# A change to a kernel

A Trainium2 kernel in Tile. Each change is traced through the code before it is run; then its result is given, and at the end why.

## The inputs

From the reference program:

~~~python
D_MODEL = 1024
BATCH = 1
SEQ = 1024
DEPTH = 1
D_MIX = D_MODEL
D_SGU = D_MIX // 2
SGU_GROUPS = 4
SGU_GROUP_DIM = D_SGU // SGU_GROUPS
CHUNK = 128
N_HEADS = 8
HEAD_DIM = (D_MIX - D_SGU) // N_HEADS
N_KV_HEADS = 2
GQA_GROUP = N_HEADS // N_KV_HEADS
ROT_DIM = HEAD_DIM // 4
ROPE_THETA = 500000.0
IDX_HEADS = 8
IDX_DIM = 64
TOPK_MAX = 256
Q_BLOCK = 128
D_FF = 4 * D_MODEL
EPS = 1e-6
COL_SIZES = (D_SGU, D_SGU,
             N_HEADS * HEAD_DIM,
             N_KV_HEADS * HEAD_DIM,
             N_KV_HEADS * HEAD_DIM,
             IDX_HEADS * IDX_DIM,
             IDX_DIM,
             IDX_HEADS)
D_IN = sum(COL_SIZES)
_first_inputs = first_inputs
_narrow_inputs = first_inputs
RWKV_WIDTH = D_MODEL // 2
RWKV_HEAD = 64
RWKV_HEADS = RWKV_WIDTH // RWKV_HEAD
DECAY_LORA = 64
AAA_LORA = 64
GATE_LORA = 128
LNX_EPS = 64e-5
DECAY_SCALE = math.exp(-0.5)
SSM_WIDTH = D_MODEL // 2
SSM_GROUP = 16
SSM_GROUPS = SSM_WIDTH // SSM_GROUP
SSM_STATE = 64
def setup_inputs(seed=0):
    out = dict(first_inputs(seed))
    for name, value in second_inputs(seed + 1).items():
        if name != "x":
            out[name + "_2"] = value
    return out
def setup_inputs(seed=0):
    import zlib
    import numpy as np
    out = dict(_drawn_inputs(seed))
    spreads = {}
    factors = {}
    for name, (base, spread) in spreads.items():
        noise = np.random.default_rng([zlib.crc32(name.encode()), seed]).standard_normal(out[name].shape)
        drawn = base * np.exp(spread * noise) if base else spread * noise
        out[name] = __import__('jax').numpy.asarray(drawn.astype(out[name].dtype))
    for name, factor in factors.items():
        out[name] = (out[name] * factor).astype(out[name].dtype)
    return out
~~~

## The kernel

This version passes the check below. Parts that the changes do not touch are left out, as marked.

~~~python
import math
from contextlib import ExitStack
from itertools import zip_longest
import concourse.bass as bass
import concourse.tile as tile
from concourse import mybir
F32 = mybir.dt.float32
F32R = mybir.dt.float32r
I32 = mybir.dt.int32
F16 = mybir.dt.float16
U8 = mybir.dt.uint8
AF = mybir.ActivationFunctionType
OP = mybir.AluOpType
AX = mybir.AxisListType
PSUM = bass.MemoryType.PSUM
# ... lines 16 to 19 left out
P = 128
# ... lines 21 to 29 left out
class Kernel:
    def __init__(self, ctx, tc, I, out):
        self.ctx, self.tc, self.nc, self.I, self.out = ctx, tc, tc.nc, I, out
# ... lines 33 to 41 left out
    def split(self, hi, lo, src, engine=None):
        with self.urgent():
            self.nc.scalar.copy(hi, src)
# ... lines 45 to 92 left out
    def stage_cols(self, t, name, rows, queue):
        nc = self.nc
        r = 0
        for key, row in rows:
# ... lines 97 to 102 left out
        nc.scalar.copy(c, ps[:, :r])
        r = 0
        for key, row in rows:
# ... lines 106 to 110 left out
        row = self.rowp.tile([P, D], F32, name="row")
# ... lines 112 to 120 left out
    def expand(self, row, cols):
        nc = self.nc
        for a in range(2):
            ps = self.mm.tile([P, 512], F32, name="mm")
            for b in range(4):
                nc.tensor.matmul(ps[:, b * P:(b + 1) * P], cols[:, 4 * a + b:4 * a + b + 1].to_broadcast([P, P]),
                                 self.ident, start=True, stop=True)
            nc.scalar.copy(row[:, a * 512:(a + 1) * 512], ps)
    def token_major(self, w, kt, c0, n, aT, in_turn=False, before=iter(())):
        pss = [self.mm.tile([P, 512], F32, name="mm") for j in range(4)]
        def part(j, k, b):
            t = slice(j * P, (j + 1) * P)
# ... lines 133 to 172 left out
        nc, I = self.nc, self.I
# ... lines 174 to 207 left out
    def norm_T(self, rows, scale, bias=None, psums=("mm", "mm"), early=0, stops=(4,)):
# ... lines 209 to 222 left out
        for kt in range(8):
# ... lines 224 to 235 left out
            with self.urgent():
                if kt % 2 == 0:
                    nc.scalar.activation(f, ps, AF.Identity, scale=scale[:, kt:kt + 1], bias=bias[:, kt:kt + 1])
                    nc.scalar.copy(hi, f)
                    nc.vector.tensor_tensor(lo, f, hi.bitcast(F32), op=OP.subtract)
                else:
                    nc.vector.tensor_scalar(f, ps, scale[:, kt:kt + 1], bias[:, kt:kt + 1], op0=OP.mult, op1=OP.add)
                    nc.scalar.copy(hi, f)
                    nc.gpsimd.tensor_tensor(lo, f, hi.bitcast(F32), op=OP.subtract)
        yield ts
    def scaled_rows(self, tiles, src=None, rstd=None, out=None, scalar=False):
# ... lines 247 to 265 left out
                    c = self.rowp.tile([P, D], F32, name="row")
# ... lines 267 to 278 left out
        nc, I = self.nc, self.I
# ... lines 280 to 285 left out
        I = self.I
# ... lines 287 to 290 left out
        I = self.I
# ... lines 292 to 300 left out
    def rope_setup(self, tmp):
        nc, I = self.nc, self.I
# ... lines 303 to 305 left out
        pf = tmp.tile([8, P], F32, name="posf")
        nc.vector.tensor_copy(pf, pi)
        ps = self.tp.tile([P, 512], F32, name="tp")
        nc.tensor.transpose(ps[:, :8], pf, self.ident[:8, :8])
        posc = tmp.tile([P, 8], F32, name="posc")
        nc.scalar.copy(posc, ps[:, :8])
# ... lines 312 to 360 left out
        for j, name, add in ((2, "G1", 0.0), (3, None, 0.0), (4, "s2", 1.0), (5, "G2", 0.0)):
# ... lines 362 to 364 left out
    def mod_cols(self, name, m, add, c=slice(0, 8)):
# ... lines 366 to 368 left out
    def gain_part(self, k0, k1, ps):
        for _ in self.ada_part(1, k0, k1, ps):
            pass
        c = slice(k0, k1)
        self.mod_cols("s1", self.col["ada"][:, 8:16][:, c], 1.0, c)
    def sgu_setup(self, pool):
        nc, I = self.nc, self.I
# ... lines 376 to 383 left out
        nc.vector.tensor_tensor(v[:, 1], v[:, 0], lower[:, None, :].to_broadcast([P, 4, P]), op=OP.mult)
# ... lines 385 to 387 left out
        nc.scalar.copy(self.wsT.rearrange("p g s -> p (g s)"), ps)
        self.gv = pool.tile([P, 512], F32, name="gv")
        self.bcast_rows(self.gv, I["g_sgu_v"][0], 512)
    def proj(self, h, xn, name, before=iter(())):
# ... lines 392 to 396 left out
    def proj_out(self, h, name, pss):
# ... lines 398 to 410 left out
        for j in range(4):
# ... lines 412 to 414 left out
            if name == "q":
                nc.scalar.copy(qk[:, :512], ps)
                self.rope(tt, qk, 0, 8)
            elif name == "kvq":
                nc.scalar.copy(qk[:, 0:128], ps[:, 0:128])
                nc.scalar.copy(qk[:, 128:384], ps[:, 256:512])
                nc.scalar.copy(qk[:, 384:512], ps[:, 128:256])
                nc.sync.dma_start(self.v_d[tt], qk[:, 384:512])
                self.rope(tt, qk, 512, 6)
            else:
                nc.scalar.copy(qk[:, :320], ps[:, :320])
                nc.scalar.activation(self.wi[:, tt, :], ps[:, 320:328], AF.Copy, scale=8 ** -0.5)
                self.rope(tt, qk, 896, 5)
    def rope(self, tt, qk, c0, nh):
# ... lines 429 to 431 left out
        c = self.cos[:, tt, None].to_broadcast([P, nh, 2, 8])
        t = self.ropep.tile([P, 8, 2, 8], F32, name="rope")[:, :nh]
        for a in range(2):
            s = self.sin[:, tt, a, None, :].to_broadcast([P, nh, 8])
# ... lines 436 to 439 left out
    def sgu(self, h, zv, zu):
        nc = self.nc
        groups = [slice(g * P, (g + 1) * P) for g in range(4)]
# ... lines 443 to 465 left out
    def ki_stack(self, tts):
        nc = self.nc
        for tt in tts:
# ... lines 469 to 471 left out
            nc.scalar.copy(hl[:, 0:64], src[:, :64])
            nc.scalar.copy(hl[:, 64:128], src[:, :64])
# ... lines 474 to 478 left out
            nc.scalar.copy(self.kiT[:, :, tt // 4, tt % 4 * P:tt % 4 * P + P],
                           ps[:, :256].rearrange("p (a t) -> p a t", a=2))
    def kv_stack(self, tts):
        nc = self.nc
        for tt in tts:
# ... lines 484 to 489 left out
            nc.scalar.copy(h4[:, :, 0, 0, :], k3)
            nc.scalar.copy(h4[:, :, 0, 1, :], k3)
# ... lines 492 to 499 left out
            nc.scalar.copy(vhl[:, :, 0:64], v3)
            nc.gpsimd.tensor_tensor(vhl[:, :, 64:128], v3, vhl[:, :, 0:64].bitcast(F32), op=OP.subtract)
    def q_parts(self, tt, c0):
# ... lines 503 to 506 left out
        for a in range(2):
# ... lines 508 to 510 left out
            nc.scalar.copy(h4[:, :, 0, :], s3)
# ... lines 512 to 522 left out
    def index_score(self, tt):
# ... lines 524 to 527 left out
        if tt >= 2:
            q = self.q_stack(self.q_parts(tt, 640))
            for b in range((n + 511) // 512):
                w = min(512, n - b * 512)
                s = slice(b * 512, b * 512 + w)
# ... lines 533 to 554 left out
        V = self.nc.vector
# ... lines 556 to 564 left out
        V.tensor_scalar(t, cnt, 256.0, 1.0, op0=OP.is_ge, op1=OP.subtract)
# ... lines 566 to 574 left out
        before = count(thr, OP.is_gt)[0]
# ... lines 576 to 605 left out
    def attend_scores(self, tt, hp, q):
# ... lines 607 to 613 left out
        for h in (2 * hp, 2 * hp + 1):
# ... lines 615 to 617 left out
            for b in range(nb):
                s = slice(b * wk, (b + 1) * wk)
# ... lines 620 to 635 left out
    def attend_out(self, tt, hp, ps_, ybT):
# ... lines 637 to 640 left out
        for s0 in range(0, tt + 1, 2):
# ... lines 642 to 646 left out
            nc.scalar.copy(t[:, 0, :w], ps[:, :w])
# ... lines 648 to 653 left out
        nc.scalar.copy(t[0:64, :256], o[64:128, :])
        for g in range(2):
            s = slice(g * P, (g + 1) * P)
# ... lines 657 to 664 left out
        nc.scalar.copy(self.ssb[tt // 4][:, tt % 4:tt % 4 + 1], ps[:, 0:1])
# ... lines 666 to 669 left out
            t = self.rowp.tile([P, D], F32, name="row")
# ... lines 671 to 682 left out
    def mix_in(self, h, mT, ybT):
# ... lines 684 to 686 left out
        pr = getattr(self, name).tile([P, 512], F32, name=name)
        for j in range(4):
            nc.tensor.matmul(pr[:, j * P:(j + 1) * P], rb[:, j:j + 1].to_broadcast([P, P]), self.ident, start=True,
                             stop=True)
        for k in range(4):
            t = self.hT.tile([P, 2, 512], F32R, name="hT")
            f = self.sm.tile([P, 520], F32, name="sm")[:, :512]
            nc.vector.scalar_tensor_tensor(f, ybT[k], self.gob[:, k:k + 1], pr, op0=OP.mult, op1=OP.mult)
            with self.urgent():
                nc.scalar.copy(t[:, 0], f)
# ... lines 697 to 718 left out
    def residual(self, h, G, os, ss, src, sums=True):
# ... lines 720 to 736 left out
    def ffn(self, hT, w_up, w_down, blocks=range(8), acc=None, gain=None, weave=None, spare=None):
        nc = self.nc
        add = acc is not None
        acc = acc or []
        ss = G = None
        for fb in blocks:
# ... lines 743 to 758 left out
            def down(cb, jj):
                pss = [self.mm.tile([P, 512], F32, name="mm") for j in range(2)]
                for ks in ((0, 1, 2), (3,)):
                    for j in range(2):
                        t = slice((jj + j) * P, (jj + j + 1) * P)
                        for k in ks:
                            self.mm3(pss[j], (fT[k][0][:, t], fT[k][1][:, t]), ws[cb][k], k == 0, k == 3)
                for j in range(2):
# ... lines 767 to 769 left out
                    with self.urgent():
                        if fb == 0 and not add:
                            nc.scalar.copy(d, pss[j])
# ... lines 773 to 822 left out
        nc, I, tc = self.nc, self.I, self.tc
# ... lines 824 to 841 left out
                    rows = [self.rowp.tile([P, D], F32, name="row") for j in range(3)]
# ... lines 843 to 893 left out
                    rows = [self.rowp.tile([P, D], F32, name="row") for j in range(3)]
# ... lines 895 to 950 left out
        after = self.ffn(hT, I["w_ff1"][0], I["w_ff2"][0], gain="G2", weave=self.s5_steps(0))
# ... lines 952 to 971 left out
        after = self.ffn(hA, *w, range(7, 8), os, gain="nf")
# ... lines 973 to 1002 left out
    def in2_out(self, h, f, ps):
        nc = self.nc
        z = self.sm.tile([P, 520], F32, name="sm")
        if f < 14:
            zz = self.sm.tile([P, 520], F32, name="sm")[:, :512]
            nc.vector.tensor_copy(z[:, 0:1], self.carry[:, f:f + 1])
            nc.scalar.copy(z[:, 1:513], ps)
            nc.vector.tensor_copy(self.carry[:, f:f + 1], z[:, 512:513])
            nc.vector.tensor_tensor(zz, z[:, 0:512], ps, op=OP.subtract)
            nc.vector.scalar_tensor_tensor(zz, zz, self.mu[:, f:f + 1], ps, op0=OP.mult, op1=OP.add)
            nc.sync.dma_start(self.z_d[h][f // 4][:, f % 4, :], zz)
        elif f < 18:
            nc.scalar.copy(z[:, :512].rearrange("p (s n) -> p s n", s=8),
                           ps.rearrange("p (n s) -> p s n", s=8))
            nc.sync.dma_start(self.u_d[h][(f - 14) * P:(f - 13) * P], z[:, :512])
        else:
            nc.scalar.activation(z[:, :512], ps, AF.Sigmoid)
            nc.sync.dma_start(self.gate_d[f - 18][h], z[:, :512])
    def rwkv_setup(self):
        nc, I = self.nc, self.I
        c = self.rkc = self.pool("rkc")
        self.stp = self.pool("stp", 2)
        self.lora = c.tile([P, 512], F32, name="lora")
        nc.sync.dma_start(self.lora[0:64], I["w_decay_up_2"][0])
        nc.sync.dma_start(self.lora[64:128], I["w_aaa_up_2"][0])
        self.wgu = c.tile([P, 512], F32, name="wgu")
        nc.sync.dma_start(self.wgu, I["w_gate_up_2"][0])
        self.reset = c.tile([P, P], F32, name="reset")
        nc.vector.memset(self.reset, 1.0)
        nc.vector.memset(self.reset.rearrange("p (c t) -> p c t", t=64)[:, :, 0:1], 0.0)
        self.mask2 = c.tile([P, 2, 64], F32, name="mask2")
        nc.gpsimd.memset(self.mask2, 1.0)
        for ch in range(2):
            q = self.mask2[64 * ch:64 * ch + 64]
            for m in range(2):
                nc.gpsimd.affine_select(q[:, m, :], q[:, m, :], pattern=[[1, 64]],
                                        compare_op=OP.is_gt if m == 0 else OP.is_ge, fill=0.0, base=0,
                                        channel_multiplier=-1)
        self.ind = c.tile([P, 4, 8], F32, name="ind")
        nc.gpsimd.memset(self.ind, 0.0)
        self.blk = c.tile([P, P], F32, name="blk")
        nc.gpsimd.memset(self.blk, 0.0)
        for e in range(2):
            r = slice(64 * e, 64 * e + 64)
            nc.gpsimd.memset(self.blk[r, r], 1.0)
            for kt in range(4):
                nc.gpsimd.memset(self.ind[r, kt, 2 * kt + e:2 * kt + e + 1], 1.0)
        self.eye2 = c.tile([P, 64], F32, name="eye2")
        nc.vector.tensor_copy(self.eye2[0:64], self.ident[0:64, 0:64])
        nc.vector.tensor_copy(self.eye2[64:128], self.ident[64:128, 64:128])
        self.eye32 = c.tile([P, 8, 32], F32, name="eye32")
        nc.gpsimd.memset(self.eye32, 0.0)
        for g in range(4):
            nc.gpsimd.affine_select(self.eye32[32 * g:32 * g + 32], self.eye32[32 * g:32 * g + 32],
                                    pattern=[[-4, 8], [1, 32]], compare_op=OP.not_equal, fill=-1.0, base=-g,
                                    channel_multiplier=0)
        self.state = self.stp.tile([P, 4, 64], F32, name="state")
        nc.vector.memset(self.state, 0.0)
        self.lt_d = [self.dram.tile([32, 32, 32], F32, name=f"lt_d{t}") for t in range(8)]
        self.tt_d = [self.dram.tile([32, 8, 4, 32], F32, name=f"tt_d{t}") for t in range(8)]
    def rwkv_pools(self, st):
        self.rk = self.pool("rk", st=st)
        self.ew = self.pool("ew", 4, st=st)
        self.TT = self.rk.tile([P, 8, P], F32, name="TT")
        self.nc.vector.memset(self.TT, 0.0)
        self.TI = self.rk.tile([P, 8, 32], F32, name="TI")
        self.nc.vector.memset(self.TI, 0.0)
    def rwkv(self, tt):
        nc = self.nc
        rk = self.rk
        h, tok = tt // 4, slice(tt % 4 * P, tt % 4 * P + P)
        C = math.exp(-0.5)
        V = nc.vector
        def big(name):
            return rk.tile([P, 4, P], F32, name=name)
        def ew():
            return self.ew.tile([P, 4, P], F32, name="ew")
        def flat(t):
            return t.rearrange("p k t -> p (k t)")
        def heads(t):
            return flat(t).rearrange("p (h d) -> p h d", h=8)
        def ps512():
            return self.tp.tile([P, 512], F32, name="tp")
        def k4(t):
            return t.rearrange("p (k t) -> p k t", k=4)
        def bc(col):
            return col[:, :, None].to_broadcast([P, 4, P])
        zr, zk, zv = big("zr"), big("zk"), big("zv")
        zw = rk.tile([P, 2, P], F32, name="zw")
        for g, dst in ((3, zw), (1, zk), (0, zr)):
            nc.sync.dma_start(dst, self.z_d[h][g][:, :, tok])
        for c in range(2):
            nc.sync.dma_start(zv[:, :, 64 - 64 * c:128 - 64 * c],
                              self.z_d[h][2][:, :, tok.start + 64 * c:tok.start + 64 * c + 64])
        nc.scalar.activation(zw[0:64, 0, :], zw[0:64, 0, :], AF.Tanh)
        nc.scalar.activation(zw[:, 1, :], zw[:, 1, :], AF.Sigmoid)
        pw, pa = ps512(), ps512()
        for kt in range(4):
            f = slice(kt * P, kt * P + P)
            nc.tensor.matmul(pw[:, f], self.lora[0:64, f], zw[0:64, 0, :], start=True, stop=True)
            nc.tensor.matmul(pa[:, f], self.lora[64:128, f], zw[64:128, 0, :], start=True, stop=True)
        sg, a = big("sg"), big("a")
        for kt in range(4):
            f = slice(kt * P, kt * P + P)
            nc.scalar.activation(sg[:, kt, :], pw[:, f], AF.Sigmoid, bias=self.w0[:, kt:kt + 1])
        for kt in range(4):
            f = slice(kt * P, kt * P + P)
            nc.scalar.activation(a[:, kt, :], pa[:, f], AF.Sigmoid, bias=self.a0[:, kt:kt + 1])
        A, Ai = big("A"), big("Ai")
        for kt in range(4):
            V.tensor_tensor_scan(A[:, kt, :], self.reset, sg[:, kt, :], 0.0, op0=OP.mult, op1=OP.add)
        V.tensor_tensor(sg, A, sg, op=OP.subtract)
        nc.scalar.activation(sg, sg, AF.Exp, scale=-C)
        nc.scalar.activation(Ai, A, AF.Exp, scale=C)
        nc.scalar.activation(A, A, AF.Exp, scale=-C)
        Ae = rk.tile([P, 4, 2], F32, name="Ae")
        V.tensor_copy(Ae, A.rearrange("p k (c t) -> p k c t", c=2)[:, :, :, 63])
        kk, sq = big("kk"), ew()
        V.tensor_tensor(kk, zk, bc(self.k_k), op=OP.mult)
        nc.scalar.activation(sq, kk, AF.Square)
        pss = ps512()
        for kt in range(4):
            nc.tensor.matmul(pss[:, :8], sq[:, kt, :], self.ind[:, kt, :], start=(kt == 0), stop=(kt == 3))
        inv = rk.tile([P, 8], F32, name="inv")
        V.tensor_scalar(inv, pss[:, :8], 1e-24, None, op0=OP.max)
        nc.gpsimd.tensor_tensor(inv, inv, self.mhalf[:, :8], op=OP.pow)
        pi = ps512()
        for i in range(8):
            nc.tensor.matmul(pi[64 * (i % 2):64 * (i % 2) + 64, i // 2 * P:i // 2 * P + P],
                             inv[:, i:i + 1].to_broadcast([P, 64]), self.ident, start=True, stop=True)
        V.tensor_tensor(kk, kk, k4(pi), op=OP.mult)
        PR = rk.tile([P, 2, 4, P], F32, name="PR")
        V.tensor_tensor(PR[:, 0], kk, sg, op=OP.mult)
        V.tensor_tensor(kk, kk, a, op=OP.mult)
        BK = rk.tile([P, 4, 4, 64], F32, name="BK")
        def c2(t):
            return t.rearrange("p k (c t) -> p k c t", c=2)
        V.tensor_tensor(BK[:, :, 0::3], c2(kk), c2(Ai), op=OP.mult)
        V.scalar_tensor_tensor(a, a, -1.0, bc(self.k_a), op0=OP.add, op1=OP.mult)
        V.scalar_tensor_tensor(a, a, 1.0, zk, op0=OP.add, op1=OP.mult)
        V.tensor_tensor(BK[:, :, 1:3], c2(a), c2(Ai), op=OP.mult)
        V.tensor_tensor(PR[:, 1], zr, A, op=OP.mult)
        MM = rk.tile([P, 8, 2, 2, 64], F32, name="MM")
        for hh in range(0, 8, 2):
            for e in range(2):
                r = slice(64 * e, 64 * e + 64)
                ps = ps512()[:, :256].rearrange("p (c a i) -> p c a i", c=2, a=2)
                for c in range(2):
                    nc.tensor.matmul(ps[:, c], BK[r, hh // 2, 2 * c:2 * c + 2, :].rearrange("p x t -> p (x t)"),
                                     PR[r, :, hh // 2, 64 * c:64 * c + 64], start=True, stop=True)
                V.tensor_tensor(MM[:, hh + e], ps, self.mask2[:, None].to_broadcast([P, 2, 2, 64]), op=OP.mult)
        lt = rk.tile([P, 8, 32], F32, name="ltc")
        for b in range(4):
            r = slice(32 * b, 32 * b + 32)
            V.tensor_copy(lt[r], MM[r, :, b // 2, 0, 32 * (b % 2):32 * (b % 2) + 32])
        for b in range(4):
            nc.sync.dma_start(self.lt_d[tt][8 * b:8 * b + 8].rearrange("h j i -> j h i"), lt[32 * b:32 * b + 32])
        L = rk.tile([P, 32, 32], F32, name="L")
        nc.sync.dma_start(L, self.lt_d[tt].rearrange("b j i -> b (j i)")[None].to_broadcast([4, 32, 1024]))
        PQ = rk.tile([P, 8, 2, 64], F32, name="PQ")
        XV = rk.tile([P, 2, 8, 64], F32, name="XV")
        TBK = rk.tile([P, 2, 512], F32, name="TBK")
        ps = ps512()
        for kt in range(4):
            self.transpose(ps[:, kt * P:kt * P + P], PR[:, 0, kt, :])
        V.tensor_copy(PQ[:, :, 0, :], ps.rearrange("p (h d) -> p h d", h=8))
        ps = ps512()
        for kt in range(4):
            self.transpose(ps[:, kt * P:kt * P + P], zv[:, kt, :])
        for c in range(2):
            r = slice(64 - 64 * c, 128 - 64 * c)
            nc.scalar.copy(XV[r, c], ps[r].rearrange("p (h d) -> p h d", h=8))
        for c in range(2):
            ps = ps512()
            for kt in range(4):
                self.transpose(ps[:, kt * P:kt * P + P],
                               BK[:, kt, 2 * c:2 * c + 2, :].rearrange("p x t -> p (x t)"))
            nc.scalar.copy(TBK[:, c], ps)
        pq = ps512()
        for c in range(2):
            r = slice(64 - 64 * c, 128 - 64 * c)
            for i in range(8):
                nc.tensor.matmul(pq[64 * c:64 * c + 64, i * 64:i * 64 + 64], MM[r, i, c, 0, :], XV[r, c, i, :],
                                 start=True, stop=True)
        nc.scalar.copy(PQ[:, :, 1, :], pq.rearrange("p (h d) -> p h d", h=8))
        pg, pb = ps512(), ps512()
        G1, W = big("G1"), big("W")
        for kt in range(4):
            f = slice(kt * P, kt * P + P)
            nc.tensor.matmul(pg[:, f], self.wgu[:, f], zw[:, 1, :], start=True, stop=True)
        V.tensor_tensor(zr, zr, bc(self.r_k), op=OP.mult)
        V.tensor_tensor(zr, zr, a, op=OP.mult)
        nc.tensor.matmul(pb, self.blk, flat(zr), start=True, stop=True)
        for c in range(2):
            V.tensor_tensor(c2(W)[:, :, c], c2(k4(pb))[:, :, c], c2(zv)[:, :, 1 - c], op=OP.mult)
        V.tensor_tensor(W, W, bc(self.lnb), op=OP.add)
        V.tensor_tensor(W, W, k4(pg), op=OP.mult)
        V.tensor_tensor(G1, k4(pg), bc(self.lnw), op=OP.mult)
        T = rk.tile([P, 8, 32], F32, name="T")
        tmp = rk.tile([P, 8, 32], F32, name="Ttmp")
        nc.gpsimd.tensor_copy(T, self.eye32)
        for j in range(31):
            n = j // 4 + 1
            w = 31 - j
            V.tensor_tensor(tmp[:, :n, :w], L[:, j:j + 1, j + 1:].to_broadcast([P, n, w]),
                            T[:, :n, j:j + 1].to_broadcast([P, n, w]), op=OP.mult)
            V.tensor_tensor(T[:, :n, j + 1:], T[:, :n, j + 1:], tmp[:, :n, :w], op=OP.subtract)
        for cg in range(4):
            nc.sync.dma_start(self.tt_d[tt][:, :, cg, :], T[32 * cg:32 * cg + 32])
        TT, TI = self.TT, self.TI
        for c in range(2):
            nc.gpsimd.memset(TT[64 * c:64 * c + 32, :, 64 * c + 32:64 * c + 64], 0.0)
        for r in range(4):
            nc.sync.dma_start(TT[32 * r:32 * r + 32, :, 32 * r:32 * r + 32],
                              self.tt_d[tt][8 * r:8 * r + 8].rearrange("h m g i -> (m g) h i"))
        for c in range(2):
            r = slice(64 * c, 64 * c + 32)
            V.transpose(TI[r], TT[r, :, 64 * c:64 * c + 32])
        pz = ps512()
        for c in range(2):
            q = slice(64 * c, 64 * c + 64)
            for i in range(8):
                nc.tensor.matmul(pz[q, i * 32:i * 32 + 32], MM[q, i, c, 0, :], TI[q, i, :], start=True, stop=True)
        Z = rk.tile([P, 8, 32], F32, name="Z")
        nc.scalar.copy(Z, pz[:, :256].rearrange("p (h j) -> p h j", h=8))
        po = ps512()
        for c in range(2):
            q, r = slice(64 * c, 64 * c + 64), slice(64 * c, 64 * c + 32)
            for i in range(8):
                nc.tensor.matmul(po[r, i * 32:i * 32 + 32], Z[q, i, :], TT[q, i, 64 * c + 32:64 * c + 64], start=True,
                                 stop=True)
        for c in range(2):
            r = slice(64 * c, 64 * c + 32)
            nc.scalar.copy(TT[r, :, 64 * c + 32:64 * c + 64], po[r, :256].rearrange("p (h i) -> p h i", h=8))
        X = rk.tile([P, 8, 64], F32, name="X")
        for hg in range(2):
            hs = slice(4 * hg, 4 * hg + 4)
            px = ps512()
            for hh in range(4):
                nc.tensor.matmul(px[:, hh * P:hh * P + P], TT[:, 4 * hg + hh, :],
                                 PQ[:, 4 * hg + hh].rearrange("p a d -> p (a d)"), start=True, stop=True)
            px = px.rearrange("p (h a d) -> p h a d", h=4, a=2)
            V.tensor_copy(X[:, hs], px[:, :, 0, :])
            for c in range(2):
# ... lines 1247 to 1279 stand in the diff
            for i in range(8):
                r = slice(64 * (i % 2), 64 * (i % 2) + 64)
                nc.tensor.matmul(pst[r, i // 2 * 64:i // 2 * 64 + 64], FT[r, i // 2, q], self.state[r, i // 2, :],
                                 start=True, stop=True)
            new = self.stp.tile([P, 4, 64], F32, name="state")
            V.tensor_tensor(new, pst[:, :256].rearrange("p (k d) -> p k d", k=4), HC[:, :, q], op=OP.add)
            V.tensor_tensor(new, new, Ae[:, :, c:c + 1].to_broadcast([P, 4, 64]), op=OP.mult)
            self.state = new
        yt, y2t = ew(), ew()
        y, y2 = heads(yt), heads(y2t)
        mu = rk.tile([P, 8], F32, name="mu8")
        py = [t[:, :256].rearrange("p (h d) -> p h d", h=4) for t in py]
        for e in range(2):
            V.tensor_reduce(mu[:, e::2], py[e], axis=AX.X, op=OP.add)
        V.tensor_scalar(mu, mu, 1.0 / 64, None, op0=OP.mult)
        for e in range(2):
            V.tensor_tensor(y[:, e::2, :], py[e], mu[:, e::2, None].to_broadcast([P, 4, 64]), op=OP.subtract)
        nc.scalar.activation(y2, y, AF.Square)
        var = rk.tile([P, 8], F32, name="var8")
        V.tensor_reduce(var, y2, axis=AX.X, op=OP.add)
        r = self.rstd(var, 8, 1.0 / 64, 64e-5, rk)
        V.tensor_tensor(y, y, r[:, :, None].to_broadcast([P, 8, 64]), op=OP.mult)
        po = ps512()
        for kt in range(4):
            self.transpose(po[:, kt * P:kt * P + P], yt[:, kt, :])
        V.tensor_tensor(G1, k4(po), G1, op=OP.mult)
        V.tensor_tensor(G1, G1, W, op=OP.add)
        nc.sync.dma_start(self.y_d[h][:, :, tok], G1)
    def s5_setup_steps(self):
        with ExitStack() as st:
            yield from self.s5_setup(st)
    def s5_setup(self, st):
        nc, I, tc = self.nc, self.I, self.tc
        V, G = nc.vector, nc.gpsimd
        d = self.dram
        self.in_d = d.tile([P, 16, 2, P], F32, name="in_d")
        self.toep_d = d.tile([P, 32, P], F32, name="toep_d")
        self.out_d = d.tile([P, 32, P], F32, name="out_d")
        self.rot_d = d.tile([P, 2, 16, 64], F32, name="rot_d")
        p = st.enter_context(tc.tile_pool(name="s5c", bufs=1))
        w = st.enter_context(tc.tile_pool(name="s5w", bufs=2))
        rows = p.tile([16, 2, P], F32, name="rows")
        ldt = p.tile([16, 2], F32, name="ldt")
        for x, n in ((0, "a_re_2"), (1, "a_im_2")):
            nc.sync.dma_start(rows[:, x], I[n][0].rearrange("(q e) s -> q (e s)", e=2))
        nc.sync.dma_start(ldt, I["log_dt_2"][0].rearrange("(q e) -> q e", e=2))
        rdt = p.tile([16, 2, 64], F32, name="rows_dt")
        V.tensor_copy(rdt, ldt[:, :, None].to_broadcast([16, 2, 64]))
        src = self.sm.tile([P, 520], F32, name="sm")[:, :512].rearrange("p (x a e s) -> p x a e s", x=2, a=2, e=2)
        for x, n in ((0, "c_re_2"), (1, "c_im_2")):
            for a in range(2):
                v = I[n][0][16 * a:16 * a + 16].rearrange("(q e) c s -> e q c s", e=2)
                for e in range(2):
                    nc.sync.dma_start(src[:, x, a, e, :], v[e])
        yield
        ps = self.mm.tile([P, 512], F32, name="mm")
        for i, r in enumerate((rows[:, 0], rows[:, 1], rdt.rearrange("q e s -> q (e s)"))):
            nc.tensor.transpose(ps[:, 16 * i:16 * i + 16], r, self.ident[:16, :16])
        cols = p.tile([P, 3, 16], F32, name="cols")
        nc.scalar.copy(cols.rearrange("p i q -> p (i q)"), ps[:, :48])
        are, aim, dt = (cols[:, i] for i in range(3))
        ps = self.mm.tile([P, 512], F32, name="mm")
        for i in range(4):
            self.transpose(ps[:, i * P:i * P + P], src[:, i // 2, i % 2].rearrange("p e s -> p (e s)"))
        ct = p.tile([P, 2, 16, 16], F32, name="ct")
        nc.scalar.copy(ct.rearrange("p x q c -> p (x q c)"), ps)
        nc.scalar.activation(dt, dt, AF.Exp)
        V.tensor_scalar(are, are, -1e-4, None, op0=OP.min)
        t0, t1, mag, ang, co, si = (p.tile([P, 16], F32, name=n) for n in ("t0", "t1", "mag", "ang", "co", "si"))
        V.tensor_tensor(t0, dt, are, op=OP.mult)
        nc.scalar.activation(mag, t0, AF.Exp)
        V.tensor_tensor(ang, dt, aim, op=OP.mult)
        self.sincos(si, ang, 0.0, p, "s5s")
        self.sincos(co, ang, 0.25, p, "s5c")
        pw = p.tile([P, 2, 9, 16], F32, name="pw")
        V.memset(pw[:, 0, 0, :], 1.0)
        V.memset(pw[:, 1, 0, :], 0.0)
        V.tensor_tensor(pw[:, 0, 1, :], mag, co, op=OP.mult)
        V.tensor_tensor(pw[:, 1, 1, :], mag, si, op=OP.mult)
        for l in range(2, 9):
# ... lines 1360 to 1367 left out
        V.tensor_tensor(t0, mag, mag, op=OP.mult)
        V.tensor_tensor(t0, t0, t0, op=OP.mult)
        V.tensor_tensor(self.rho, t0, t0, op=OP.mult)
        V.tensor_scalar(ang, ang, 8.0, None, op0=OP.mult)
# ... lines 1372 to 1376 left out
        for l in range(6):
            k = 1 << l
            a, b = w.tile([P, 16, 32], F32, name="cma")[:, :, :k], w.tile([P, 16, 32], F32, name="cmb")[:, :, :k]
            er, ei = (rot[x][:, :, k - 1:k].to_broadcast([P, 16, k]) for x in range(2))
# ... lines 1381 to 1390 left out
        V.tensor_tensor(t0, are, are, op=OP.mult)
        V.tensor_tensor(t1, aim, aim, op=OP.mult)
        V.tensor_tensor(den, t0, t1, op=OP.add)
        V.reciprocal(den, den)
        V.tensor_scalar(nr, pw[:, 0, 1, :], -1.0, None, op0=OP.add)
        V.tensor_tensor(t0, nr, are, op=OP.mult)
        V.tensor_tensor(t1, pw[:, 1, 1, :], aim, op=OP.mult)
        V.tensor_tensor(cr, t0, t1, op=OP.add)
        V.tensor_tensor(cr, cr, den, op=OP.mult)
        V.tensor_tensor(t0, pw[:, 1, 1, :], are, op=OP.mult)
        V.tensor_tensor(t1, nr, aim, op=OP.mult)
        V.tensor_tensor(ci, t0, t1, op=OP.subtract)
        V.tensor_tensor(ci, ci, den, op=OP.mult)
        def cmul(xr, xi, br, bi, or_, oi, neg_i=False):
            shape = [P, 16, 16]
            xr = xr[:, :, None].to_broadcast(shape)
            xi = xi[:, :, None].to_broadcast(shape)
# ... lines 1408 to 1430 left out
        for e in range(2):
            r = slice(64 * e, 64 * e + 64)
# ... lines 1433 to 1450 left out
        for s in range(8):
# ... lines 1452 to 1454 left out
            for a in range(4):
                nc.scalar.copy(big[a][:, :, s * 16:s * 16 + 16],
# ... lines 1457 to 1460 left out
        for a in range(4):
            IN = self.hT.tile([P, 8, P], F32, name="hT")
            for i in range(2):
# ... lines 1464 to 1466 left out
                nc.scalar.copy(IN[:, 4 * i:4 * i + 4, :], ps.rearrange("p (b s) -> p b s", b=4))
# ... lines 1468 to 1474 left out
    def s5_pools(self, st):
# ... lines 1476 to 1483 left out
        nc.vector.tensor_copy(self.decay[:, :, 1:], self.rho[:, :, None].to_broadcast([P, 16, 64]))
# ... lines 1485 to 1493 left out
    def s5(self, h):
        nc = self.nc
        V = nc.vector
        X = self.xs5
        if h:
            V.tensor_copy(X[:, :, :, 0], self.s5last)
        else:
            V.memset(X[:, :, :, 0], 0.0)
# ... lines 1502 to 1505 left out
        for kt in range(4):
            IN = self.s5_w(self.in_d[:, 4 * kt:4 * kt + 4].rearrange("p q x s -> p (q x) s"))
            ps = self.tp.tile([P, 512], F32, name="tp").rearrange("p (x q n) -> p x q n", x=2, q=4)
            for q in range(4):
                for x in range(2):
                    for e in range(2):
                        r = slice(64 * e, 64 * e + 64)
                        nc.tensor.matmul(ps[r, x, q, :], IN[:, 2 * q + x, r], u[:, 8 * kt + 2 * q + e, :], start=True,
                                         stop=True)
            for x in range(2):
                nc.scalar.copy(X[:, x, 4 * kt:4 * kt + 4, 1:65], ps[:, x])
        co, si = self.rot[:, 0], self.rot[:, 1]
        t0, t1 = self.s5t[:, 0], self.s5t[:, 1]
        xr, xi = X[:, 0, :, 1:], X[:, 1, :, 1:]
# ... lines 1520 to 1527 left out
        for x in range(2):
            f = X[:, x].rearrange("p q n -> p (q n)")
            V.tensor_tensor_scan(f, self.decay.rearrange("p q n -> p (q n)"), f, 0.0, op0=OP.mult, op1=OP.add)
        rotate(OP.subtract, OP.add)
        if h == 0:
            self.s5last = self.consts.tile([P, 2, 16], F32, name="s5last")
            V.tensor_copy(self.s5last, X[:, :, :, 64])
        Xs = self.s5t.rearrange("p a q n -> p (a q) n")
        for e in range(2):
            for x in range(2):
                src, dst = X[64 * e:64 * e + 64, x, :, 0:64], Xs[64 * x:64 * x + 64, e::2, :]
                if e == x:
                    nc.gpsimd.tensor_copy(dst, src)
                else:
                    nc.scalar.copy(dst, src)
# ... lines 1543 to 1561 left out
    def merge_in(self, h):
        nc = self.nc
        y5, yr = [], []
        with ExitStack() as st:
            yin = self.pool("yin", 4, st=st)
            for k in range(4):
# ... lines 1568 to 1572 left out
                nc.scalar.copy(t4[:, 0], fp)
# ... lines 1574 to 1582 left out
    def merge(self, h, y5, yr):
        nc, I = self.nc, self.I
        sb = []
        for db in range(4):
            wa = self.load_w(I["w_glu_2"][0], 0, 4, db * 256, 256)
            wb = self.load_w(I["w_glu_2"][0], 0, 4, D + db * 256, 256)
            for m in range(2):
                d = db * 2 + m
                ms = slice(m * P, m * P + P)
# ... lines 1592 to 1606 left out
        for db in range(4):
            wp = self.load_w(I["w_rwkv_proj_2"][0], 0, 4, db * 256, 256)
            for m in range(2):
                d = db * 2 + m
                ms = slice(m * P, m * P + P)
# ... lines 1612 to 1642 left out
    I = {k: nc.dram_tensor(k, v.shape, mybir.dt.from_np(v.dtype), kind="ExternalInput").ap() for k, v in arrays.items()}
# ... lines 1644 to 1648 left out
~~~

## The check

Each version is built for the chip and then run in the instruction-level simulator with its race detector on. The run must end, and the outputs must be finite and agree with the reference within bounds. A version can fail by a data race, a semaphore race, a deadlock, NaN or inf, wrong values, a read of memory that it has not written, or a refusal by the build. The simulator fills memory that was never written with NaN and refuses most reads of bytes that still belong to an earlier tile. Tile gives a tile its slot at its first write; tiles of one tag take their slots in the order in which the code first writes them, while other ready work may be reordered; a deadlock over slots is found when the kernel is built. The race detector takes semaphore waits and drains, with what follows from them, as order. Queue order serves between TensorE's matmuls and transposes, except in the row-tile case below; on another engine it does not order a compute instruction's write after an earlier compute instruction's read, whatever the distance. It also counts as data races, when nothing orders them, two engines on one PSUM bank and 32-partition quadrant, reads included; two matmuls from different row tiles of one tiling mode into one bank and quadrant; and two Pool instructions in which different Q7 cores both read or both write the same 16 partitions, the cores being counted from each operand's start partition. A wait on an engine's compute instruction covers its earlier compute instructions. Most reads of SBUF or PSUM bytes last written under another tensor's name are refused, padding included.

## Change 1, to the kernel above

~~~diff
--- before.py
+++ after.py
@@ -1247,33 +1247,41 @@
                 q = slice(64 * c, 64 * c + 64)
                 nc.scalar.copy(XV[q, c, hs], px[q, :, 1, :])
         RT, FT, HC = ew(), ew(), ew()
-        for c in range(2):
-            q = slice(64 * c, 64 * c + 64)
-            pr = ps512()[:, :256]
+        def pair(i):
+            return slice(64 * (i % 2), 64 * (i % 2) + 64), slice(i // 2 * 64, i // 2 * 64 + 64)
+        chunks = [(c, slice(64 * c, 64 * c + 64)) for c in range(2)]
+        pr = ps512().rearrange("p (c x) -> p c x", c=2)
+        for c, q in chunks:
             for i in range(8):
-                r = slice(64 * (i % 2), 64 * (i % 2) + 64)
-                nc.tensor.matmul(pr[r, i // 2 * 64:i // 2 * 64 + 64], X[q, i, :], MM[q, i, c, 1, :], start=True,
-                                 stop=True)
-            V.tensor_tensor(RT[:, :, q], pr.rearrange("p (k t) -> p k t", k=4), PR[:, 1, :, q], op=OP.add)
-        for c in range(2):
-            q = slice(64 * c, 64 * c + 64)
-            pf, ph = ps512(), ps512()
+                r, o = pair(i)
+                nc.tensor.matmul(pr[r, c, o], X[q, i, :], MM[q, i, c, 1, :], start=True, stop=True)
+        for c, q in chunks:
+            V.tensor_tensor(RT[:, :, q], pr[:, c].rearrange("p (k t) -> p k t", k=4), PR[:, 1, :, q], op=OP.add)
+        pf = ps512().rearrange("p (c x) -> p c x", c=2)
+        for c, q in chunks:
             for i in range(8):
-                r, hc = slice(64 * (i % 2), 64 * (i % 2) + 64), slice(i * 64, i * 64 + 64)
-                o = slice(i // 2 * 64, i // 2 * 64 + 64)
-                nc.tensor.matmul(pf[r, o], X[q, i, :], TBK[q, c, hc], start=True, stop=True)
-                nc.tensor.matmul(ph[r, o], TBK[:, c, hc], XV[:, c, i, :], start=True, stop=True)
-            V.tensor_tensor(FT[:, :, q], pf[:, :256].rearrange("p (k d) -> p k d", d=64),
+                r, o = pair(i)
+                nc.tensor.matmul(pf[r, c, o], X[q, i, :], TBK[q, c, i * 64:i * 64 + 64], start=True, stop=True)
+        for c, q in chunks:
+            V.tensor_tensor(FT[:, :, q], pf[:, c].rearrange("p (k d) -> p k d", d=64),
                             self.eye2[:, None, :].to_broadcast([P, 4, 64]), op=OP.add)
-            nc.scalar.copy(HC[:, :, q], ph[:, :256].rearrange("p (k d) -> p k d", d=64))
+        ph = ps512().rearrange("p (c x) -> p c x", c=2)
+        for c, q in chunks:
+            for i in range(8):
+                r, o = pair(i)
+                nc.tensor.matmul(ph[r, c, o], TBK[:, c, i * 64:i * 64 + 64], XV[:, c, i, :], start=True, stop=True)
+        for c, q in chunks:
+            nc.scalar.copy(HC[:, :, q], ph[:, c].rearrange("p (k d) -> p k d", d=64))
         py = [ps512(), ps512()]
-        for c in range(2):
-            q = slice(64 * c, 64 * c + 64)
+        for c, q in chunks:
             for i in range(8):
-                r = slice(64 * (i % 2), 64 * (i % 2) + 64)
-                o = py[i % 2][q, i // 2 * 64:i // 2 * 64 + 64]
-                nc.tensor.matmul(o, MM[:, i, c, 1, :], XV[:, c, i, :], start=True, stop=False)
-                nc.tensor.matmul(o, RT[r, i // 2, q], self.state[r, i // 2, :], start=False, stop=True)
+                nc.tensor.matmul(py[i % 2][q, pair(i)[1]], MM[:, i, c, 1, :], XV[:, c, i, :], start=(i < 2), stop=False,
+                                 skip_group_check=True)
+        for c, q in chunks:
+            for i in range(8):
+                r, o = pair(i)
+                nc.tensor.matmul(py[i % 2][q, o], RT[r, i // 2, q], self.state[r, i // 2, :], start=False, stop=True,
+                                 skip_group_check=True)
             if tt == 7 and c == 1:
                 break
             pst = ps512()
~~~

### Trace

1. The diff is one hunk in `rwkv`, with five parts.
- `pair(i)` and `chunks` are new helpers: `r` = partitions 64·(i%2)..+64, `o` = columns 64·(i//2)..+64, `q` = partitions 64c..64c+64.
- `pr`: two PSUM tiles of tag `tp` (one per c) become one tile viewed [128, 2, 256]. All 16 matmuls come first, then the two adds into `RT`.
- `pf`: the same merge, two `tp` tiles into one, then the two adds into `FT`.
- `ph`: the same merge, in a loop of its own, then the two ScalarE copies into `HC`.
- `py`: the `MM`×`XV` matmuls for both chunks move ahead of the state loop with `start=(i < 2)`. The `RT`×`self.state` matmuls stay in the loop with `start=False`. Both get `skip_group_check=True`.

2. Shapes and space. `ps512()` is [128, 512] fp32, 2048 bytes a partition, one bank. `pr[r, c, o]` is [64, 64] at columns 256c + 64·(i//2). For c=0, i=0 that is partitions 0-63, columns 0-63. For c=0, i=5 it is partitions 64-127, columns 128-191. For c=1, i=7 it is partitions 64-127, columns 448-511, inside the bank. `pr[:, c]` is 256 wide and splits as k=4, t=64, which matches `RT[:, :, q]`. `pf[:, c]` and `ph[:, c]` split as d=64, k=4. Each block is written once: 8 values of i give 2 partition halves × 4 column blocks per c. The `tp` tiles of this stretch fall from 6 to 3 before `py`, and no SBUF tile is added. Operands keep their engines: VectorE reads one PSUM input and one SBUF input, ScalarE reads PSUM.

3. Do the `pr` matmuls of the two chunks come from one row tile? The line is `nc.tensor.matmul(pr[r, c, o], X[q, i, :], MM[q, i, c, 1, :], start=True, stop=True)`. The Trainium skill, "TensorE: Matmul & The Clock Gate", states that the row of the tile position is the partition at which `lhsT` and `rhs` start in SBUF, and the column is the partition at which the output starts in PSUM. Both operands are sliced by `q`, so K=64 and M=64 on every trip.
- c=0, i=0: row 0, column 0, quadrants 0-1.
- c=0, i=1: row 0, column 64, quadrants 2-3.
- c=0, i=6 and i=7: row 0, quadrants 0-1 and 2-3.
- c=1, i=0: row 64, column 0, quadrants 0-1.
- c=1, i=1: row 64, column 64, quadrants 2-3.
- c=1, i=7: row 64, quadrants 2-3.

The output partitions follow i%2 and not c. So row tile 0 and row tile 64, of the same 64×64 tiling mode, both write quadrants 0-1 and both write quadrants 2-3 of one tile.

4. What kept them apart before, and what is left? The old loop called `pr = ps512()[:, :256]` inside `for c in range(2)`, so each row tile had its own tile. Those were either two banks, or one slot reused only after VectorE had read it, which is a semaphore wait. Now `pr = ps512().rearrange(...)` stands outside the loop, and all 16 matmuls target one bank. The Trainium skill, "PSUM — Partial Sum Buffer", states that different row tiles cannot access one bank at the same time, that software has to synchronise them, and that disjoint columns in the same bank and quadrant still collide. Tile gives two TensorE instructions queue order only, and the check does not accept queue order across these row tiles.

5. Does some wait on the c=1 matmuls imply completion of the c=0 matmuls? The c=1, i=0 matmul reads `X[64:128, 0, :]` and `MM[64:128, 0, 1, 1, :]`. `X` is written by `V.tensor_copy(X[:, hs], px[:, :, 0, :])` and `MM` by the masked `V.tensor_tensor(MM[:, hh + e], ...)`. Both producers precede every `pr` matmul and depend on none of them. The only readers of `pr` are the two `RT` adds, which now come after all 16 matmuls in program order, so no write-after-read wait falls between c=0 and c=1. The columns differ (0-255 against 256-511), so the two groups share no bytes either. No printed line puts a wait or drain between c=0, i=6 and c=1, i=0 on quadrants 0-1. This is a bank conflict across row tiles, present from tt=0 and independent of the data.

6. `pf`. `nc.tensor.matmul(pf[r, c, o], X[q, i, :], TBK[q, c, i * 64:i * 64 + 64], ...)` has the same pattern: rows from `q`, output partitions from i%2, one tile for both c. The interleaved `ph` matmuls and the per-chunk allocation are gone. The same conflict occurs here, later than in `pr`.

7. `ph`. `TBK[:, c, ...]` and `XV[:, c, i, :]` span 128 partitions, so K=128 and the row is 0 on all 16 trips. Queue order serves. Every matmul has `start=True, stop=True` on its own columns, so clearing the bits loses nothing. The only reader is ScalarE, after all writes. This merge is sound.

8. `py`, first loop. For c=0, i=0 starts `py[0]` on partitions 0-63 and i=1 starts `py[1]`. Each start clears the written-bits of its bank in quadrants 0-1. Then i=2, 4, 6 write columns 64-127, 128-191, 192-255 of `py[0]` with clear bits and overwrite. For c=1 the starts at i=0 and i=1 clear quadrants 2-3 only, and the bits of chunk 0 stay set. This is the form with one start per bank and quadrant and disjoint columns.

9. `py`, second loop. `RT[r, i // 2, q]` and `self.state[r, i // 2, :]` start at partition 64·(i%2), and the target is `py[i % 2]`. Row tile 0 writes only `py[0]` and row tile 64 only `py[1]`. The bits are set from step 8, so each matmul adds once. `pst` is a separate `tp` tile, and two live tiles do not share a bank, so its starts leave the `py` bits alone. For c=1 `self.state` is the `new` of c=0, as before. At tt=7 the `break` comes after the c=1 matmuls. `py[0]`, `py[1]` and `pst` are live together as in the old code, so slot demand does not rise. The definition of `skip_group_check` is not printed, and the verdict does not rest on it.

10. Reads of unwritten bytes. `XV[q, c]` is written by the `px` copies for both `hs`, and the other half `XV[64-64c:128-64c, c]` by the earlier transpose copy, all ahead of the moved matmuls. `MM` is written in full. `RT`, `FT` and `HC` receive both column halves `q`. The `py` readers take `[:, :256]`, which step 8 covers in full.

11. Weighing. Shapes, values, written-bits and slots hold in steps 2 and 7 to 10. The fault of steps 3 to 5 is structural and met on every schedule: row tiles 0 and 64 write one bank and quadrant of `pr` with nothing but queue order between them. The `pf` conflict ranks second. The forecast is a data race, reported as a PSUM bank conflict on the `pr` matmuls at tt=0.

Verdict before the run: it fails with a data race (chance of passing: 4 in 100).

### Result

The version failed with a data race.

~~~text
PsumBankConflict: PSUM bank conflict (core 0): PE WRITE(tp_11325) and the earlier PE WRITE(tp_11325) both use PSUM bank 5, partitions 0-31, and nothing orders them: the earlier instruction is PE instruction #5101 and engine PE is only synchronized with PE instructions through #5089. PSUM collision: two Tensor Engine matmuls from different row tiles (stationary operands at SBUF partitions 0 and 64, tiling mode 64x64) write the same PSUM bank quadrant (partitions 0-63 and 0-63) without ordering. The PE array runs different row tiles of one tiling mode concurrently; on trn2 this is NRT error 1004 (PSUM_COLLISION) at 4 or more fp32 columns per matmul and silently wrong sums at 1-2 columns.
Prior Instruction I-11332 :  PE Matmult out=[dt.float32@tp_11325_set+192:[[512, 64], [1, 64]]] in=[dt.float32@MM_11084_set+1600:[[2048, 64], [1, 64]], dt.float32@X_11305_set+384:[[512, 64], [1, 64]]] start_tensor_calc=True stop_tensor_calc=True tile_size=(64, 64) tile_position=(0, 0) 
Current Instruction I-11334 :  PE Matmult out=[dt.float32@tp_11325_set+256:[[512, 64], [1, 64]]] in=[dt.float32@MM_11084_set+131264:[[2048, 64], [1, 64]], dt.float32@X_11305_set+32768:[[512, 64], [1, 64]]] start_tensor_calc=True stop_tensor_calc=True tile_size=(64, 64) tile_position=(64, 0) 
~~~

## Trying a fix

Steps 3 to 5 found this: I-11332 is the `pr` matmul for c=0, i=7 (`X` byte offset 384, column 192), and I-11334 is c=1, i=1 (column 256), both on output partitions 64-127. Step 6 gives the same slip in `pf`. Here each row tile is given its own bank, so both receive one tile per c.

~~~diff
--- before.py
+++ after.py
@@ -1251,18 +1251,18 @@
             return slice(64 * (i % 2), 64 * (i % 2) + 64), slice(i // 2 * 64, i // 2 * 64 + 64)
         chunks = [(c, slice(64 * c, 64 * c + 64)) for c in range(2)]
-        pr = ps512().rearrange("p (c x) -> p c x", c=2)
+        pr = [ps512()[:, :256] for c in range(2)]
         for c, q in chunks:
             for i in range(8):
                 r, o = pair(i)
-                nc.tensor.matmul(pr[r, c, o], X[q, i, :], MM[q, i, c, 1, :], start=True, stop=True)
+                nc.tensor.matmul(pr[c][r, o], X[q, i, :], MM[q, i, c, 1, :], start=True, stop=True)
         for c, q in chunks:
-            V.tensor_tensor(RT[:, :, q], pr[:, c].rearrange("p (k t) -> p k t", k=4), PR[:, 1, :, q], op=OP.add)
-        pf = ps512().rearrange("p (c x) -> p c x", c=2)
+            V.tensor_tensor(RT[:, :, q], pr[c].rearrange("p (k t) -> p k t", k=4), PR[:, 1, :, q], op=OP.add)
+        pf = [ps512()[:, :256] for c in range(2)]
         for c, q in chunks:
             for i in range(8):
                 r, o = pair(i)
-                nc.tensor.matmul(pf[r, c, o], X[q, i, :], TBK[q, c, i * 64:i * 64 + 64], start=True, stop=True)
+                nc.tensor.matmul(pf[c][r, o], X[q, i, :], TBK[q, c, i * 64:i * 64 + 64], start=True, stop=True)
         for c, q in chunks:
-            V.tensor_tensor(FT[:, :, q], pf[:, c].rearrange("p (k d) -> p k d", d=64),
+            V.tensor_tensor(FT[:, :, q], pf[c].rearrange("p (k d) -> p k d", d=64),
                             self.eye2[:, None, :].to_broadcast([P, 4, 64]), op=OP.add)
         ph = ps512().rearrange("p (c x) -> p c x", c=2)
~~~

Within each `pr[c]` and `pf[c]` all eight matmuls now start at the same row, so queue order serves; reuse of a bank waits for the VectorE add. Two tiles of a pair are live together, no more than `py` already demands, and this stretch uses five `tp` tiles against the old six. `ph` stays merged. The remaining risk is the moved `py` starts, whose written-bits depend on i=0 and i=1 being issued before the later columns; program order makes that likely. Chance of passing: 87 in 100.

The patched version passed the check.

The patched version passed, though it was not run on a chip. The patch cures the fault: `pr[c]` and `pf[c]` each receive one row tile. It gives up the merged `pr` and `pf` tiles and keeps `ph` and the `py` move. The `pf` hunk was not tested alone.

The cause misreads the message. Its offsets count elements, and `tile_position=(0, 0)` and `(64, 0)` give c=0, i=6 and c=1, i=0, both on output partitions 0-63.

## Why change 1 failed

The rule stands in the message and in the Trainium skill, "PSUM — Partial Sum Buffer": different row tiles of one tiling mode must not write one bank and quadrant unordered, even at different columns. The kernel before the change took `ps512()` for `pr` and `pf` inside the `c` loop, so each row tile had its own tile.

A chip would be harmed too: that page reports error 1004 at 4 or more fp32 columns per matmul, and these write 64 (not run on a chip).

The trace in hindsight. Steps 3 to 5 decided it, and step 5 named the reported pair, c=0, i=6 against c=1, i=0.

The second fault, `pf` in step 6, was never reported by itself, since the failing run stopped at `pr` and the patched version splits both. The patched version keeps the merged `ph`, in line with step 7, and its pass bears that out in the simulator. It also keeps the `py` loops of steps 8 and 9 with `skip_group_check`, and no wrong values came of them. Step 11's "tt=0" is likely, but the message names no `tt`. Step 4 could not see the depth of the `tp` pool and covered both cases.

To carry over. When a change merges per-chunk PSUM tiles into one bank, list for each matmul the start partition of its operands and the partitions of its output. Matmuls from different row tiles of one tiling mode that write the same quadrant with only queue order between them conflict even at disjoint columns, while full-128-row matmuls such as those into `ph` can share the bank.
